# A change to a kernel

A Trainium2 kernel in raw Bass. Each change is traced through the code before it is run; then its result is given, and at the end why.

## The inputs

From the reference program:

~~~python
D_MODEL = 1024
BATCH = 1
SEQ = 512
DEPTH = 2
MEM_LEN = 256
EPS = 1e-6
ROPE_THETA = 500000.0
Q_BLOCK = 128
DIFF_HEADS = 8
DIFF_HEAD_DIM = 64
DIFF_V_DIM = 2 * DIFF_HEAD_DIM
DIFF_ROT_DIM = DIFF_HEAD_DIM // 4
DIFF_QK_WIDTH = DIFF_HEADS * 2 * DIFF_HEAD_DIM
DIFF_V_WIDTH = DIFF_HEADS * DIFF_V_DIM
DIFF_LAMBDA_STD = 0.1
MLA_HEADS = 8
MLA_Q_LORA = 512
MLA_KV_LORA = 256
MLA_NOPE_DIM = 64
MLA_ROPE_DIM = 32
MLA_V_DIM = 64
MLA_QK_DIM = MLA_NOPE_DIM + MLA_ROPE_DIM
MLA_V_WIDTH = MLA_HEADS * MLA_V_DIM
CROSS_HEADS = 4
CROSS_HEAD_DIM = 128
CROSS_WIDTH = CROSS_HEADS * CROSS_HEAD_DIM
N_BRANCHES = 3
FFN_HIDDEN = -(-8 * D_MODEL // (3 * 256)) * 256
IN_SIZES = (DIFF_QK_WIDTH, DIFF_QK_WIDTH, DIFF_V_WIDTH, MLA_Q_LORA, MLA_KV_LORA, MLA_ROPE_DIM, CROSS_WIDTH, N_BRANCHES * D_MODEL)
IN_COLS = sum(IN_SIZES)
IN_SPLIT_POINTS = tuple(sum(IN_SIZES[:j + 1]) for j in range(len(IN_SIZES) - 1))
kernel_name = "hybrid_diffattn_mla_memxattn_gated_trunk"
def setup_inputs(seed: int = 0) -> dict:
    key = jax.random.key(seed)
    ks = iter(jax.random.split(key, 32))
    def w(shape):
        return jax.random.normal(next(ks), shape, jnp.float32) * (shape[-2] ** -0.5)
    def gain(shape):
        return 1.0 + 0.02 * jax.random.normal(next(ks), shape, jnp.float32)
    x = jax.random.normal(next(ks), (BATCH, SEQ, D_MODEL), jnp.float32)
    mem = jax.random.normal(next(ks), (BATCH, MEM_LEN, D_MODEL), jnp.float32)
    offsets = jax.random.randint(next(ks), (BATCH, 1), 0, 1024, dtype=jnp.int32)
    positions = offsets + jnp.arange(SEQ, dtype=jnp.int32)[None, :]
    return {
        "x": x,
        "mem": mem,
        "positions": positions,
        "attn_norm_w": gain((DEPTH, D_MODEL)),
        "w_in": w((DEPTH, D_MODEL, IN_COLS)),
        "diff_lambda": DIFF_LAMBDA_STD * jax.random.normal(next(ks), (DEPTH, 4, DIFF_HEAD_DIM), jnp.float32),
        "diff_subln_w": gain((DEPTH, DIFF_V_DIM)),
        "w_o_diff": w((DEPTH, DIFF_V_WIDTH, D_MODEL)),
        "mla_q_norm_w": gain((DEPTH, MLA_Q_LORA)),
        "mla_w_uq": w((DEPTH, MLA_Q_LORA, MLA_HEADS * MLA_QK_DIM)),
        "mla_kv_norm_w": gain((DEPTH, MLA_KV_LORA)),
        "mla_w_ukv": w((DEPTH, MLA_KV_LORA, MLA_HEADS * (MLA_NOPE_DIM + MLA_V_DIM))),
        "w_o_mla": w((DEPTH, MLA_V_WIDTH, D_MODEL)),
        "mem_norm_w": gain((DEPTH, D_MODEL)),
        "w_mem_kv": w((DEPTH, D_MODEL, 2 * CROSS_WIDTH)),
        "w_o_cross": w((DEPTH, CROSS_WIDTH, D_MODEL)),
        "w_out": w((DEPTH, D_MODEL, D_MODEL)),
        "ffn_norm_w": gain((DEPTH, D_MODEL)),
        "w_gate_up": w((DEPTH, D_MODEL, 2 * FFN_HIDDEN)),
        "w_down": w((DEPTH, FFN_HIDDEN, D_MODEL)),
        "final_norm_w": gain((D_MODEL,)),
    }
def setup_inputs(seed=0):
    import zlib
    import numpy as np
    out = dict(_drawn_inputs(seed))
    spreads = {}
    factors = {'attn_norm_w': 2.793,
     'diff_subln_w': 4.478,
     'mla_q_norm_w': 8.0,
     'mla_kv_norm_w': 8.0,
     'mem_norm_w': 8.0,
     'ffn_norm_w': 2.901,
     'final_norm_w': 2.949}
    for name, (base, spread) in spreads.items():
        noise = np.random.default_rng([zlib.crc32(name.encode()), seed]).standard_normal(out[name].shape)
        drawn = base * np.exp(spread * noise) if base else spread * noise
        out[name] = __import__('jax').numpy.asarray(drawn.astype(out[name].dtype))
    for name, factor in factors.items():
        out[name] = (out[name] * factor).astype(out[name].dtype)
    return out
~~~

## The kernel

This version passes the check below. Parts that the changes do not touch are left out, as marked.

~~~python
import math
from contextlib import ExitStack
import numpy as np
import concourse.bass as bass
from concourse import mybir
F32 = mybir.dt.float32
F32R = mybir.dt.float32r
BF16 = mybir.dt.bfloat16
I32 = mybir.dt.int32
ACT = mybir.ActivationFunctionType
ALU = mybir.AluOpType
AX = mybir.AxisListType
P = 128
D = 1024
SEQ = 512
MEM = 256
DEPTH = 2
# ... lines 18 to 20 left out
NT = SEQ // P
NM = MEM // P
HEADS = 8
CROSS = 4
ROT_D, ROT_M = 16, 32
Q_LORA, KV_LORA = 512, 256
# ... lines 27 to 30 left out
HALF = SEQ // 2
KV_ROWS = ((0, 3), (3, 3), (6, 2))
DIFF_SCALE = 64 ** -0.5
MLA_SCALE = 96 ** -0.5
CROSS_SCALE = 128 ** -0.5
C_CKV, C_XQ = 3584, 3872
# ... lines 37 to 43 stand in the diff
GATES_N, GATES_A, GATES_Z, GATES_B, GATES_L = 0, 1, 4, 5, 19
NOPE, ROPE_M, V_M = 64, 32, 64
CAUSAL = NT * (NT + 1) // 2 * P
G_ATTN, G_FFN, G_MEM, G_Q, G_KV, G_SUB, G_LAM, G_N = 0, 8, 16, 24, 28, 30, 31, 32
GAIN_COLS = DEPTH * G_N + KD
def q_off(t):
    return P * t * (t + 1) // 2
def k_off(j):
    return P * (NT * j - j * (j - 1) // 2)
class Tally:
    def __init__(self, sem, by, before=1, **stages):
        self.sem, self.by, self.start, total = sem, by, {}, 0
        for name, (per, steps) in stages.items():
            self.start[name] = (total, per)
            total += per * steps
        self.total, self.before = total, before
    def at(self, layer, stage, step=0, k=0):
        base, per = self.start[stage]
        return layer * self.total + step * per + (self.before + base + k)
    def index(self, layer, stage, step=0, k=0):
        base, per = self.start[stage]
        return layer * self.total + step * per + (base + k)
    def end(self, layers):
        return self.before + layers * self.total
def build_trunk(nc, x, mem, x_rows, mem_rows, positions, w_in, w_ckv, diff_lambda, w_o_diff, mla_w_uq, mla_w_ukv, w_o_mla, w_mem_kv,
                w_o_cross, w_out, w_gate_up, w_down, gain_cols, out, table_scratch, x_scratch, gate_scratch, rstd_scratch):
    ctx = ExitStack()
    with ctx:
        def sem(name):
            return ctx.enter_context(nc.semaphore(name))
# ... lines 74 to 76 left out
        def here(name, shape, dt=F32):
            t = nc.alloc_sbuf_tensor_at(name, shape, dt, offset=cursor[0])
            size = int(np.prod(shape[1:])) * (2 if dt == BF16 else 4)
            cursor[0] += (size + 31) // 32 * 32
            return t
        x_at = cursor[0]
        xT = here("xT", [P, KD, SEQ])
        def over_x(name, n, dt=F32R):
# ... lines 85 to 91 stand in the diff
        h_lo = here("h_lo", [P, KD, SEQ], F32R)
        raw = [here(f"raw{s}", [P, KD * P]) for s in range(2)]
        w_hi = [here(f"w_hi{s}", [P, KD * P], F32R) for s in range(4)]
        w_lo = [here(f"w_lo{s}", [P, KD * P], F32R) for s in range(4)]
        tables_d = here("tables_d", [P, 2, SEQ])
# ... lines 97 to 108 left out
        ident = here("ident", [P, P])
        mask = here("mask", [P, 2, P])
        ones = here("ones", [P, P])
        ones_r = here("ones_r", [P, P], F32R)
# ... lines 113 to 120 stand in the diff
        pool_mark = here("pool_mark", [P, 4])
        rstd_m = here("rstd_m", [P, MEM])
        assert cursor[0] <= nc.sbuf_usable_end, (cursor[0], nc.sbuf_usable_end)
        def at(name, offset, shape, dt=F32):
            return nc.alloc_sbuf_tensor_at(name, shape, dt, offset=base + offset)
        KB = 1024
# ... lines 127 to 139 left out
        ckv_lo = at("ckv_lo", 52 * KB, [P, KVT, SEQ], F32R)
# ... lines 141 to 146 stand in the diff
        v_lo = at("v_lo", T + 22 * KB, [P, NT, P], F32R)
# ... lines 148 to 150 left out
        mqT = at("mqT", T + 32 * KB, [P, SEQ])
        mkT = at("mkT", T + 34 * KB, [P, SEQ])
# ... lines 153 to 196 left out
        score = [bank("score0"), bank("score1"), bank("score2")]
# ... lines 198 to 203 left out
        SLOTS = dict(N=(5, 1), C=(4, CROSS - 1), A=(6, 1), Z=(9, 1), B=(5, HEADS - 1), L=(5, 1), E=(8, 2), F=(4, 2), G=(4, FT // 2), H=(8, 4))
        slot_hi = Tally(sem("slot_hi"), "act", **SLOTS)
        assert sum(per * steps for per, steps in SLOTS.values()) % 4 == 0
        slot_lo = Tally(sem("slot_lo"), "pool", 2, **SLOTS)
        slot_done = Tally(sem("slot_done"), "pe", **SLOTS)
        tile_done = Tally(sem("tile_done"), "pe", Z=(9, 1))
        uq_copied = Tally(sem("uq_copied"), "act", Z=(4, 1))
        k_nope_copied = Tally(sem("k_nope_copied"), "act", Z=(4, 1))
        mv_high = Tally(sem("mv_high"), "act", Z=(4, 1))
        mv_split = Tally(sem("mv_split"), "ve", Z=(4, 1))
        mq_copied = Tally(sem("mq_copied"), "act", B=(1, HEADS))
# ... lines 215 to 221 stand in the diff
        FLIPS = dict(C=(4, CROSS), B=(7, HEADS))
# ... lines 223 to 225 left out
        ATT = dict(C=(1, CROSS), B=(2, HEADS))
        att_full = Tally(sem("att_full"), "pe", **ATT)
        att_read = Tally(sem("att_read"), "ve", **ATT)
        kv_copied = Tally(sem("kv_copied"), "ve", C=(2, CROSS))
        xq_copied = Tally(sem("xq_copied"), "ve", C=(1, CROSS))
# ... lines 231 to 247 left out
        SQ = dict(C=(1, CROSS), F=(4, 2), H=(2, 4))
        sum_high = Tally(sem("sum_high"), "act", A=(1, 1), N2=(1, 1))
        sum_split = Tally(sem("sum_split"), "ve", A=(1, 1), N2=(1, 1))
        tile_ready = Tally(sem("tile_ready"), "ve", **SQ)
        sq_done = Tally(sem("sq_done"), "act", **SQ)
        sq_added = Tally(sem("sq_added"), "ve", 2, **SQ)
# ... lines 254 to 259 left out
        kv_rooted = Tally(sem("kv_rooted"), "act", A=(2, 1))
# ... lines 261 to 268 stand in the diff
        NORM = dict(A=(QT + KVT, 1), F=(4, 2), H=(2, 4))
# ... lines 270 to 305 left out
        y_scaled = [sem("y_scaled0"), sem("y_scaled1")]
# ... lines 307 to 313 stand in the diff
            kv_squared, kv_meaned, kv_rooted, kv_ready, kv_flipped, a_squared, inv_ready, p_scaled, a_added, a_high, a_split, pair_ready, pair_hi, pair_lo, gl_ready, memh_hi, memh_lo,
# ... lines 315 to 318 left out
        def ring(stage, s, e=0):
            first, per = slot_done.start[stage]
            return (first + e * per + s) % 4
        def of_head(n, k):
            return ("Z", 0, (8, 0, 7)[k]) if n == 0 else ("B", n - 1, (0, 1, 3)[k])
        V, Q, K = range(3)
        def flip_of(h, k):
# ... lines 326 to 331 stand in the diff
# ... lines 332 to 336 left out
        def _(sp):
# ... lines 338 to 462 left out
            def low(s):
                for c in range(0, KD * P, 2 * P):
                    cols = slice(c, c + 2 * P)
                    ins = g.tensor_tensor(w_lo[s][:, cols], raw[s % 2][:, cols], w_hi[s][:, cols].bitcast(F32), ALU.subtract)
                ins.then_inc(slot_lo.sem, 1)
# ... lines 468 to 477 left out
        def _(pe):
# ... lines 479 to 528 left out
            def split_sum(split, read, hi, lo):
                pe.wait_ge(sum_split.sem, split)
                pe.wait_ge(ssq_read.sem, read)
                mm(ssq[:, :], ones_r[:, :], hi[:, :], start=True, stop=False)
                mm(ssq[:, :], ones_r[:, :], lo[:, :], start=False, stop=True).then_inc(ssq_full.sem, 1)
# ... lines 534 to 551 stand in the diff
                if part == 0:
                    pe.wait_ge(prob_ready.sem, prob_ready.at(l, "B", h, n + 1))
                fills = ((0,), (1,)) if part == 0 else ((2, 3),)
                for f, js in enumerate(fills):
# ... lines 556 to 563 left out
                pe.wait_ge(flip_read.sem, flip_read.at(l, "B", h, 7))
                pe.wait_ge(att_read.sem, att_read.at(l, "B", h, 1))
                product([(att[:, j * P:SEQ], v_hi[:, j, :], v_lo[:, j, :], pt_hi[:, k_off(j):k_off(j) + SEQ - j * P],
                          pt_lo[:, k_off(j):k_off(j) + SEQ - j * P]) for j in range(NT)]).then_inc(att_full.sem, 1)
            def latent_attend(l, h):
                pe.wait_ge(flip_read.sem, flip_read.at(l, "B", h, 4))
                pe.wait_ge(att_read.sem, att_read.at(l, "B", h))
                for j in range(NT):
                    cols = slice(k_off(j), k_off(j) + SEQ - j * P)
# ... lines 573 to 576 left out
                pe.wait_ge(v_copied.sem, v_copied.at(l, "B", h, 1))
# ... lines 578 to 595 left out
            def latent_keys(l, banks):
                width = KV_LORA + ROPE_M
                pe.wait_ge(exp_done.sem, exp_done.at(l, "B", 0))
                pe.wait_ge(flip_read.sem, flip_read.at(l, "B", 0))
                for s, (k0, n) in enumerate(KV_ROWS):
                    w = ring("A", 3 + s)
                    pe.wait_ge(slot_lo.sem, slot_lo.at(l, "A", 0, 4 + s))
                    for t, b in enumerate(banks):
                        c = slice(t * P, (t + 1) * P)
                        for k in range(n):
                            o, m, first = b[:, 0:width], slice(k * width, (k + 1) * width), k0 + k == 0
# ... lines 607 to 619 left out
            def value_tiles(l, s, banks):
                w = ring("Z", s)
                pe.wait_ge(slot_lo.sem, slot_lo.at(l, "Z", 0, s + 1))
                for t, b in enumerate(banks):
                    pe.wait_ge(k_nope_copied.sem, k_nope_copied.at(l, "Z", 0, t + 1))
                    c = slice(t * P, (t + 1) * P)
                    product([(b[:, :], ckv_hi[:, k, c], ckv_lo[:, k, c], w_hi[w][:, 512 * k:512 * k + 512], w_lo[w][:, 512 * k:512 * k + 512])
                             for k in range(KVT)]).then_inc((tile_done if t < 3 else slot_done).sem, 1)
            def head_squares(l, h):
                pe.wait_ge(a_split.sem, a_split.at(l, "B", h, 1))
                mm(proj[1][:, :], ones_r[:, :], sq_hi[:, :], start=True, stop=True).then_inc(ssq_full.sem, 1)
# ... lines 631 to 637 stand in the diff
                    return ring("B", s, h)
                unit(l, "B", h, 0, 0, (gate_copied, gate_copied.at(l, "B", h)) if h else (diff_ready, diff_ready.at(l, "B", 0, 2)),
                     KD, h_rhs, w=w(0)).then_inc(slot_done.sem, 1)
                if h:
# ... lines 642 to 653 stand in the diff
                causal_flip(l, h, 1, 0)
                unit(l, "B", h, 4, 0, (gate_copied, gate_copied.at(l, "B", h, 1)), 4, h_rhs, stop=False, w=w(4))
                causal_flip(l, h, 1, 1)
                unit(l, "B", h, 4, 0, None, 4, lambda k: h_rhs(k + 4), first=4 * P, start=False, w=w(4)).then_inc(slot_done.sem, 1)
# ... lines 658 to 660 left out
            def last_head(l, h):
                def gate(i, b, free):
                    unit(l, "L", 0, i, b, free, KD, h_rhs).then_inc(slot_done.sem, 1)
                gate(0, 0, (gate_copied, gate_copied.at(l, "L")))
# ... lines 665 to 675 stand in the diff
                causal_flip(l, h, 1, 0)
                unit(l, "L", 0, 4, 0, (gate_copied, gate_copied.at(l, "L", 0, 3)), 4, h_rhs, stop=False)
                causal_flip(l, h, 1, 1)
                unit(l, "L", 0, 4, 0, None, 4, lambda k: h_rhs(k + 4), first=4 * P, start=False).then_inc(slot_done.sem, 1)
                causal_attend(l, h)
                pe.wait_ge(exp_done.sem, exp_done.at(l, "B", h + 1))
# ... lines 682 to 698 left out
                pe.wait_ge(kv_copied.sem, kv_copied.at(l, "C", i, 1))
                pe.wait_ge(xq_copied.sem, xq_copied.at(l, "C", i, 1))
                pe.wait_ge(exp_done.sem, exp_done.at(l, "C", i))
# ... lines 702 to 706 left out
                pe.wait_ge(prob_ready.sem, prob_ready.at(l, "C", i, 1))
# ... lines 708 to 713 left out
                pe.wait_ge(flip_read.sem, flip_read.at(l, "C", i, 4))
                pe.wait_ge(att_read.sem, att_read.at(l, "C", i))
# ... lines 716 to 718 left out
                pe.wait_ge(kv_copied.sem, kv_copied.at(l, "C", i, 2))
# ... lines 720 to 723 left out
                unit(l, "C", i, 0, 0, (kv_copied, kv_copied.at(l, "C", i + 1)), KD, h_rhs).then_inc(slot_done.sem, 1)
# ... lines 725 to 729 left out
                unit(l, "C", i, 3, 1, (kv_copied, kv_copied.at(l, "C", i + 1, 1)), KD, h_rhs).then_inc(slot_done.sem, 1)
# ... lines 731 to 763 left out
                pe.wait_ge(sq_added.sem, sq_added.at(l, "C"))
# ... lines 765 to 784 left out
                    project_mem(l, "C", i, 1, 1, (tile_ready, tile_ready.at(l, "C", i + 1)))
# ... lines 786 to 795 left out
                    pe.wait_ge(flip_read.sem, flip_read.at(l, "C", i, 2))
# ... lines 797 to 813 left out
                query_tiles(l, 3, (proj[1], att), ((diff_ready, diff_ready.at(l, "B", 0, 1)), (mla_ready, mla_ready.at(l, "Z", 0, 2))))
# ... lines 815 to 819 left out
                pe.wait_ge(ssq_read.sem, ssq_read.at(l, "B", 0))
# ... lines 821 to 849 left out
                                pe.wait_ge(ssq_read.sem, ssq_read.at(l, "B", HEADS))
# ... lines 851 to 931 left out
        def _(act):
            sc = nc.scalar
# ... lines 934 to 958 left out
            def exps(l, stage, step, n, k, p, scale):
                _, bias, total, _ = stat[k]
                act.wait_ge(bias_ready.sem, bias_ready.at(l, stage, step, n + 1))
                for t in range(NT):
                    if stage == "C":
                        src, dst = score[t // 2][:, (t % 2) * MEM:(t % 2 + 1) * MEM], p[:, t * MEM:(t + 1) * MEM]
                    else:
                        b, c = {3: (0, 0), 2: (1, 0), 0: (1, 384), 1: (2, 0)}[t]
# ... lines 967 to 972 stand in the diff
            def causal_high(l, h, n, part):
                k = 1 + 3 * n
                if part == 0:
                    act.wait_ge(att_full.sem, att_full.at(l, "B", h, n))
# ... lines 977 to 981 left out
                act.wait_ge(att_full.sem, att_full.at(l, "B", h))
# ... lines 983 to 1004 left out
            def squares(l, stage, step, k, src):
                act.wait_ge(tile_ready.sem, tile_ready.at(l, stage, step, k + 1))
                act.wait_ge(sq_added.sem, sq_added.at(l, stage, step, k))
                scale = (Q_LORA if stage == "C" else D) ** -0.5
# ... lines 1009 to 1021 left out
                act.wait_ge(diff_ready.sem, diff_ready.at(l, "B", h, 1))
                copy(q1[0:64, :], mid[0:64, :]).then_inc(qk_hi.sem, 1)
                copy(q2[64:P, :], mid[64:P, :]).then_inc(qk_hi.sem, 1)
            def key_high(l, h):
                act.wait_ge(diff_ready.sem, diff_ready.at(l, "B", h, 2))
                copy(k1[0:64, :], mid[0:64, :]).then_inc(qk_hi.sem, 1)
                copy(k2[64:P, :], mid[64:P, :]).then_inc(qk_hi.sem, 1)
                copy(k1[64:P, :], mid[0:64, :]).then_inc(qk_hi.sem, 1)
                copy(k2[0:64, :], mid[64:P, :]).then_inc(qk_hi.sem, 1)
            def outs_high(l, k):
                copy(outs_hi[:, k, :], outs[:, k, :]).then_inc(outs_split_hi.sem, 1)
            def att_mla(l, h):
                act.wait_ge(att_full.sem, att_full.at(l, "B", h, 1))
                copy(att_low[0:V_M, :], att[V_M:2 * V_M, :]).then_inc(low_copied.sem, 1)
            def att_square(l, h):
                act.wait_ge(att_full.sem, att_full.at(l, "B", h, 2))
                act.wait_ge(ssq_full.sem, ssq_full.at(l, "B", h))
# ... lines 1039 to 1049 stand in the diff
                copy(sq_hi[0:64, :], a_sq[0:64, :]).then_inc(a_high.sem, 1)
            def head(l, h):
                n = h + 1
                exps(l, "B", h, 0, "m", p_a, MLA_SCALE)
                split_ahead(l, "B", h, 0, h)
                if h:
                    rms(l, "B", h - 1, 0, proj[1])
# ... lines 1057 to 1072 stand in the diff
                att_mla(l, h)
# ... lines 1074 to 1083 left out
            def last_head(l, h):
                exps(l, "B", h, 0, "m", p_a, MLA_SCALE)
                split_ahead(l, "L", 0, 0)
                rms(l, "B", h - 1, 0, proj[1])
                copy_gate(l, "L", 0, 0, 0, 0)
# ... lines 1089 to 1106 stand in the diff
                    act.wait_ge(gate_stored[b].sem, gate_stored[b].at(l, "L"))
                act.wait_ge(gate_n_stored.sem, gate_n_stored.at(l, "N", 0, 16))
                act.wait_ge(mla_ready.sem, mla_ready.at(l, "B", h, 1))
                act.wait_ge(mq_copied.sem, mq_copied.at(l, "B", h, 1))
                for e in range(2):
                    load_gates(l, 0, e)
                store_gate(l, "L", 0, 2, GATES_L + 2)
# ... lines 1114 to 1120 stand in the diff
                causal_high(l, h, 1, 1)
                outs_high(l, SPLIT[11])
                act.wait_ge(att_read.sem, att_read.at(l, "B", h, 1))
                outs_high(l, SPLIT[12])
# ... lines 1125 to 1133 left out
                exps(l, "C", i, 0, "m", p_a, CROSS_SCALE)
            def cross_high(l, i):
                act.wait_ge(att_full.sem, att_full.at(l, "C", i))
# ... lines 1137 to 1139 left out
                act.wait_ge(att_full.sem, att_full.at(l, "C", i))
# ... lines 1141 to 1195 left out
                    act.wait_ge(tile_ready.sem, tile_ready.at(l, "C"))
# ... lines 1197 to 1298 left out
                act.wait_ge(att_read.sem, att_read.at(l, "B", HEADS))
# ... lines 1300 to 1370 left out
            for half in range(2):
                cols, pair_t, t = slice(half * HALF, (half + 1) * HALF), slice(2 * half, 2 * half + 2), 2 * half + 1
# ... lines 1373 to 1386 left out
        def _(ve):
# ... lines 1388 to 1395 left out
            def chain(ins):
                state["n"] += 1
                ins.then_inc(vec_step.sem, 1)
                ve.wait_ge(vec_step.sem, state["origin"] + state["n"])
# ... lines 1400 to 1403 left out
            def rope(dst, src, rows, cos, sin, mask, last):
                ve.wait_ge(last[0].sem, last[1])
# ... lines 1406 to 1408 left out
                return v.tensor_tensor(dst[rows, :], mid[rows, :], rot[rows, :], ALU.add)
            def query_low(l, h):
                for k, (q, hi, lo) in enumerate(((q1, slice(0, 64), slice(64, P)), (q2, slice(64, P), slice(0, 64)))):
                    ve.wait_ge(qk_hi.sem, qk_hi.at(l, "B", h, k + 1))
# ... lines 1413 to 1419 stand in the diff
                    ins = v.tensor_tensor(k_lo[rows, :], mid[rows, :], k[rows, :].bitcast(F32), ALU.subtract)
                ins.then_inc(qk_split.sem, 1)
            def maxima(l, stage, step, n, k, scale):
                top, bias, _, _ = stat[k]
                if stage == "B":
                    for b, (c, tiles) in enumerate(((3 * P, 1), (2 * P, 2), (P, 1))):
                        ve.wait_ge(score_full.sem, score_full.at(l, stage, step, 3 * n + b + 1))
                        s = score[b][:, c:c + tiles * P]
                        ins = v.tensor_tensor(s, s, mask[:, 0:tiles, :].rearrange("p a n -> p (a n)"), ALU.add)
                    chain(ins)
                for t in (range(NT) if stage == "C" else (3, 2, 0, 1)):
                    if stage == "C":
                        src = score[t // 2][:, (t % 2) * MEM:(t % 2 + 1) * MEM]
                    else:
                        b, c = {3: (0, 0), 2: (1, 0), 0: (1, 384), 1: (2, 0)}[t]
                        src = score[b][:, c:c + (t + 1) * P]
                    if stage == "C" and t % 2 == 0:
                        ve.wait_ge(score_full.sem, score_full.at(l, stage, step, t // 2 + 1))
# ... lines 1438 to 1450 stand in the diff
                    ins = v.tensor_scalar(s, s, inv[:, t:t + 1], None, ALU.mult)
                return ins
            def flip_low(l, stage, step, k, dst, src, hi):
                ve.wait_ge(flip_hi.sem, flip_hi.at(l, stage, step, k + 1))
                v.tensor_tensor(dst, src, hi.bitcast(F32), ALU.subtract).then_inc(flip_read.sem, 1)
# ... lines 1456 to 1486 left out
                ve.wait_ge(low_copied.sem, low_copied.at(l, "B", h, 1))
                v.tensor_tensor(outs[half_of(h), 8 + h // 2, :], att[0:V_M, :], att_low[0:V_M, :], ALU.add).then_inc(att_read.sem, 1)
            def out_qk(l, h, which, b, last=None):
                stage, step, s = of_head(h, which)
                ve.wait_ge(slot_done.sem, slot_done.at(l, stage, step, s + 1))
                last = last or (qk_split, qk_split.at(l, "B", h, 1 if which == K else 0))
# ... lines 1493 to 1501 left out
            def norm(l, stage, k0, src, gain, n, hi, lo):
                def low(k):
                    ve.wait_ge(pair_hi.sem, pair_hi.at(l, stage, 0, k0 + k + 1))
                    v.tensor_tensor(lo[:, k, :], pair[:, (k0 + k) % 2, :], hi[:, k, :].bitcast(F32), ALU.subtract).then_inc(pair_lo.sem, 1)
# ... lines 1506 to 1513 left out
            def add_square(l, stage, step, k, acc):
                ve.wait_ge(sq_done.sem, sq_done.at(l, stage, step, k + 1))
                v.tensor_tensor(acc[:, :], acc[:, :], square[:, :], ALU.add).then_inc(sq_added.sem, 1)
                ve.wait_ge(sq_added.sem, sq_added.at(l, stage, step, k + 1))
            def sum_lo_rest(high, dst, src, hi):
                ve.wait_ge(sum_high.sem, high)
                v.tensor_tensor(dst[:, :], src[:, :], hi[:, :].bitcast(F32), ALU.subtract).then_inc(sum_split.sem, 1)
            def outs_low(l, k):
# ... lines 1522 to 1533 stand in the diff
                v.tensor_tensor(a_sq[0:64, :], a_sq[0:64, :], sq_up[0:64, :], ALU.add).then_inc(a_added.sem, 1)
            def square_low(l, h):
                ve.wait_ge(a_high.sem, a_high.at(l, "B", h, 1))
                v.tensor_tensor(sq_hi[64:P, :], a_sq[0:64, :], sq_hi[0:64, :].bitcast(F32), ALU.subtract).then_inc(a_split.sem, 1)
            def out_diff(l, h):
                ve.wait_ge(rms_ready.sem, rms_ready.at(l, "B", h, 1))
                v.scalar_tensor_tensor(one(outs, h), att[:, :], gl[:, G_SUB:G_SUB + 1], rstd[:, :], ALU.mult, ALU.mult).then_inc(att_read.sem, 1)
            def head(l, h):
                n = h + 1
                begin(l, "B", h)
# ... lines 1544 to 1558 stand in the diff
                if h:
# ... lines 1560 to 1569 left out
            def last_head(l, h):
# ... lines 1571 to 1582 stand in the diff
                    outs_low(l, k)
                causal_low(l, h, 1, 0)
                for k in SPLIT[9:11]:
# ... lines 1586 to 1616 left out
                ve.wait_ge(att_full.sem, att_full.at(l, "C", i, 1))
# ... lines 1618 to 1743 left out
            for l in range(DEPTH):
# ... lines 1745 to 1795 left out
                for k in range(KVT):
                    ve.wait_ge(pair_hi.sem, pair_hi.at(l, "A", 0, QT + k + 1))
                    v.scalar_tensor_tensor(ckv_lo[:, k, :], score[1 + k][:, :], gl[:, G_KV + k:G_KV + k + 1], ckv_hi[:, k, :].bitcast(F32),
                                           ALU.mult, ALU.subtract).then_inc(pair_lo.sem, 1)
# ... lines 1800 to 1807 stand in the diff
                out_qk(l, 0, K, proj[0], (mla_ready, mla_ready.at(l, "Z", 0, 3)))
                key_low(l, 0, lambda: out_v(l, 0, 1))
                maxima(l, "B", 0, 0, "m", MLA_SCALE)
# ... lines 1811 to 1911 left out
        for first, name in ((G_ATTN, "attn_norm_w"), (G_FFN, "ffn_norm_w"), (G_MEM, "mem_norm_w"), (G_Q, "mla_q_norm_w"),
                            (G_KV, "mla_kv_norm_w"), (G_SUB, "diff_subln_w")):
# ... lines 1914 to 1916 left out
    for first, rows in layout.items():
# ... lines 1918 to 1920 left out
    widths.update(w_ckv=KV_LORA + ROPE_M, mla_w_ukv=HEADS * NOPE)
# ... lines 1922 to 1955 left out
~~~

## The check

Each version is built for the chip and then run in the instruction-level simulator with its race detector on. The run must end, and the outputs must be finite and agree with the reference within bounds. A version can fail by a data race, a semaphore race, a deadlock, NaN or inf, wrong values, a read of memory that it has not written, or a refusal by the build. The simulator fills memory that was never written with NaN and refuses most reads of bytes that still belong to an earlier tile. The race detector takes semaphore waits and drains, with what follows from them, as order. Queue order serves between TensorE's matmuls and transposes, except in the row-tile case below; on another engine it does not order a compute instruction's write after an earlier compute instruction's read, whatever the distance. It also counts as data races, when nothing orders them, two engines on one PSUM bank and 32-partition quadrant, reads included; two matmuls from different row tiles of one tiling mode into one bank and quadrant; and two Pool instructions in which different Q7 cores both read or both write the same 16 partitions, the cores being counted from each operand's start partition. A wait on an engine's compute instruction covers its earlier compute instructions. Most reads of SBUF or PSUM bytes last written under another tensor's name are refused, padding included.

## Change 1, to the kernel above

~~~diff
--- before.py
+++ after.py
@@ -37,7 +37,7 @@
 T_DQ, T_DK, T_DV, T_CQ, T_XQ, T_GATE = 0, 8, 16, 24, 28, 32
 MASKED = -3.0e38
 LN_EXP = "natural_log_exp_and_others"
-SPLIT = (0, 1, 2, 3, 4, 5, 8, 9, 10, 6, 12, 13, 11, 14, 15, 7)
+SPLIT = (0, 1, 2, 3, 4, 5, 8, 9, 6, 10, 12, 13, 11, 14, 15, 7)
 AHEAD = 3
 WARM = 14
 GATES = 3 * KD
@@ -85,7 +85,7 @@
             return nc.alloc_sbuf_tensor_at(name, [P, SEQ], dt, offset=x_at + n * SEQ * 4)
         q1, q2 = over_x("q1_hi_lo", 0), over_x("q2_lo_hi", 1)
         k1, k2 = over_x("k1_hi_hi", 2), over_x("k2_hi_hi", 3)
-        k1_lo, k2_lo = over_x("k1_lo_zero", 4), over_x("k2_zero_lo", 5)
+        k_lo = over_x("k1_lo_k2_lo", 4)
         gate_out = [over_x(f"gate_out{b}", 6 + b, F32) for b in range(2)]
         h_at = cursor[0]
         h_hi = here("h_hi", [P, KD, SEQ], F32R)
@@ -113,8 +113,8 @@
         gains = here("gains", [P, P])
         gl = here("gl", [P, G_N])
         stat = {k: [here(f"{n}_{k}", [P, NT]) for n in ("top", "bias", "total", "inv")]
-                for k in ("m", "d1", "d2")}
-        lam_scale = here("lam_scale", [P, NT])
+                for k in ("m", "long", "short")}
+        lam_scale = {k: here(f"lam_scale_{k}", [P, NT]) for k in ("long", "short")}
         rstd_n, rstd_n2, kv_mean, kv_scale = (here(n, [P, NT]) for n in ("rstd_n", "rstd_n2", "kv_mean", "kv_scale"))
         warm = here("warm", [P, 1])
         eps = here("eps", [P, 1])
@@ -141,6 +141,7 @@
         T = 56 * KB
         p_a = at("p_a", T, [P, CAUSAL])
         p_b = at("p_b", T + 5 * KB, [P, CAUSAL])
+        p_c = at("p_c", 53 * KB, [P, 6 * P])
         pt_hi = at("pt_hi", T + 10 * KB, [P, CAUSAL], F32R)
         pt_lo = at("pt_lo", T + 15 * KB, [P, CAUSAL], F32R)
         v_hi = at("v_hi", T + 20 * KB, [P, NT, P], F32R)
@@ -215,7 +216,8 @@
         low_copied = Tally(sem("low_copied"), "act", B=(1, HEADS))
         om_done = Tally(sem("om_done"), "pe", E=(4, 2))
         SETS = dict(C=(1, CROSS), B=(3, HEADS))
-        score_full = Tally(sem("score_full"), "pe", C=(2, CROSS), B=(9, HEADS))
+        score_full = Tally(sem("score_full"), "pe", C=(2, CROSS), B=(8, HEADS))
+        lower_done = Tally(sem("lower_done"), "pe", B=(1, HEADS))
         bias_ready = Tally(sem("bias_ready"), "ve", **SETS)
         exp_done = Tally(sem("exp_done"), "act", C=(4, CROSS), B=(12, HEADS))
         prob_ready = Tally(sem("prob_ready"), "ve", C=(1, CROSS), B=(2, HEADS))
@@ -261,8 +263,8 @@
         kv_ready = Tally(sem("kv_ready"), "ve", Z=(NT, 1))
         kv_flipped = Tally(sem("kv_flipped"), "pe", Z=(3, 1))
         a_squared = Tally(sem("a_squared"), "act", B=(2, HEADS))
-        inv_ready = Tally(sem("inv_ready"), "ve", B=(1, HEADS))
-        p_scaled = Tally(sem("p_scaled"), "act", B=(1, HEADS))
+        inv_ready = Tally(sem("inv_ready"), "ve", B=(2, HEADS))
+        p_scaled = Tally(sem("p_scaled"), "act", B=(2, HEADS))
         a_added = Tally(sem("a_added"), "ve", B=(1, HEADS))
         a_high = Tally(sem("a_high"), "act", B=(1, HEADS))
         a_split = Tally(sem("a_split"), "ve", B=(1, HEADS))
@@ -307,7 +309,7 @@
         vec_step = Tally(sem("vec_step"), "ve", N1=(4, 1), C=(2, CROSS), A=(1, 1), P=(14, 1), B=(13, HEADS - 1), L=(7, 1),
                          E=(4, 2), N2=(4, 1), G=(2, FT // 2))
         tallies = [
-            sq_done, sq_added, sum_high, sum_split, slot_hi, slot_done, tile_done, uq_copied, k_nope_copied, mv_high, mv_split, mq_copied, low_copied, om_done, score_full, bias_ready,
+            sq_done, sq_added, sum_high, sum_split, slot_hi, slot_done, tile_done, uq_copied, k_nope_copied, mv_high, mv_split, mq_copied, low_copied, om_done, score_full, lower_done, bias_ready,
             exp_done, prob_ready, flip_full, flip_hi, flip_read, att_full, att_read, kv_copied,
             mla_ready, diff_ready, qk_hi, qk_split, x_stored, x_loaded, mem_loaded, xq_copied, v_copied, gate_copied, *gate_stored, gate_n_stored,
             *gate_loaded, gate_scaled, ssq_full, ssq_read, rms_ready, tile_ready, rstd_done, rstd_stored, rstd_loaded, kv_done,
@@ -326,6 +328,16 @@
             return flip[(7 * h + k) % 2]
         def half_of(h):
             return slice(64 * (h % 2), 64 * (h % 2) + 64)
+        def map_tiles(part):
+            if part == "long":
+                return ((score[0][:, 0:512], 0, 3), (score[1][:, 0:512], 1, 3), (score[2][:, 0:256], 0, 1), (score[2][:, 256:512], 1, 1))
+            return ((score[0][:, 0:384], 0, 2), (score[0][:, 384:512], 0, 0), (score[1][:, 0:384], 1, 2), (score[1][:, 384:512], 1, 0))
+        def map_home(part, second, t):
+            if not second:
+                return p_b[:, q_off(t):q_off(t) + (t + 1) * P]
+            if part == "short":
+                return p_a[:, q_off(t):q_off(t) + (t + 1) * P]
+            return p_c[:, 0:512] if t == 3 else p_c[:, 512:768]
         def rope_of(h):
             return slice(ROPE_M * (h % 4), ROPE_M * (h % 4) + ROPE_M)
         def start_counts(engine, by):
@@ -534,18 +546,35 @@
             def flip_bank(l, stage, step, k):
                 pe.wait_ge(flip_read.sem, flip_read.at(l, stage, step, k - 1) if stage == "B" or k else flip_read.at(l, stage, step, 0))
                 return flip_of(step, k) if stage == "B" else flip[k % 2]
-            def causal_scores(l, h, n):
-                pe.wait_ge(exp_done.sem, exp_done.at(l, "B", h, 4 * n))
+            def map_scores(l, h, part):
+                pe.wait_ge(exp_done.sem, exp_done.at(l, "B", h, 4 if part == "long" else 6))
+                upper, lower = slice(0, 64), slice(64, P)
+                for n, (o, second, t) in enumerate(map_tiles(part)):
+                    q, k = ((q1, k1), (q2, k2))[second]
+                    opens = n != 3 if part == "long" else n % 2 == 0
+                    mm(o, q[:, t * P:(t + 1) * P], k[:, 0:(t + 1) * P], start=opens, stop=False)
+                def low(b, c, second, t, k0, width, stop):
+                    rows, q = (lower, q2) if second else (upper, q1)
+                    return mm(score[b][:, c:c + width], q[rows, t * P:(t + 1) * P], k_lo[rows, k0:k0 + width], start=False, stop=stop)
+                if part == "long":
+                    low(2, 256, 1, 1, 0, 256, False).then_inc(lower_done.sem, 1)
+                    low(0, 0, 0, 3, 0, 512, True).then_inc(score_full.sem, 1)
+                    low(1, 0, 1, 3, 0, 512, True).then_inc(score_full.sem, 1)
+                    pe.wait_ge(lower_done.sem, lower_done.at(l, "B", h, 1))
+                    low(2, 0, 0, 1, 0, 256, True).then_inc(score_full.sem, 1)
+                else:
+                    for t, c, last in ((2, 0, False), (0, 384, True)):
+                        for second in range(2):
+                            ins = low(second, c, second, t, 0, (t + 1) * P, last)
+                            if last:
+                                ins.then_inc(score_full.sem, 1)
+            def causal_scores(l, h):
+                pe.wait_ge(exp_done.sem, exp_done.at(l, "B", h))
                 for b, group in enumerate(((3,), (2, 0), (1,))):
                     for t in group:
                         o = score[b][:, 384 * (t == 0):384 * (t == 0) + (t + 1) * P]
                         cols = slice(t * P, (t + 1) * P)
-                        if n == 0:
-                            ins = mm(o, mqT[0:96, cols], mkT[0:96, 0:(t + 1) * P], start=t != 0, stop=t == group[-1])
-                        else:
-                            q, k, k_lo = ((q1, k1, k1_lo), (q2, k2, k2_lo))[n - 1]
-                            mm(o, q[:, cols], k[:, 0:(t + 1) * P], start=t != 0, stop=False)
-                            ins = mm(o, q[:, cols], k_lo[:, 0:(t + 1) * P], start=False, stop=t == group[-1])
+                        ins = mm(o, mqT[0:96, cols], mkT[0:96, 0:(t + 1) * P], start=t != 0, stop=t == group[-1])
                     ins.then_inc(score_full.sem, 1)
             def causal_flip(l, h, n, part):
                 p, k0 = (p_a, 1) if n == 0 else (p_b, 4)
@@ -631,7 +660,7 @@
             def latent_scores(l, h):
                 pe.wait_ge(mla_ready.sem, mla_ready.at(l, "B", h, 1))
                 pe.wait_ge(mq_copied.sem, mq_copied.at(l, "B", h, 1))
-                causal_scores(l, h, 0)
+                causal_scores(l, h)
             def head(l, h):
                 n = h + 1
                 def w(s):
@@ -642,12 +671,12 @@
                     pe.wait_ge(diff_ready.sem, diff_ready.at(l, "B", h, 2))
                     head_squares(l, h - 1)
                 pe.wait_ge(qk_split.sem, qk_split.at(l, "B", h, 2))
-                causal_scores(l, h, 1)
+                map_scores(l, h, "long")
                 causal_flip(l, h, 0, 0)
                 unit(l, "B", h, 1, 1, (ssq_read, ssq_read.at(l, "B", h)) if h else (v_copied, v_copied.at(l, "B", 0, 1)),
                      KD, h_rhs, w=w(1)).then_inc(slot_done.sem, 1)
                 causal_flip(l, h, 0, 1)
-                causal_scores(l, h, 2)
+                map_scores(l, h, "short")
                 unit(l, "B", h, 2, 0, (v_copied, v_copied.at(l, "B", n, 1)), KD, h_rhs, w=w(2)).then_inc(slot_done.sem, 1)
                 latent_attend(l, h)
                 unit(l, "B", h, 3, 1, (diff_ready, diff_ready.at(l, "B", n, 1)), KD, h_rhs, w=w(3)).then_inc(slot_done.sem, 1)
@@ -665,11 +694,11 @@
                 pe.wait_ge(diff_ready.sem, diff_ready.at(l, "B", h, 2))
                 head_squares(l, h - 1)
                 pe.wait_ge(qk_split.sem, qk_split.at(l, "B", h, 2))
-                causal_scores(l, h, 1)
+                map_scores(l, h, "long")
                 causal_flip(l, h, 0, 0)
                 gate(1, 1, (ssq_read, ssq_read.at(l, "B", h)))
                 causal_flip(l, h, 0, 1)
-                causal_scores(l, h, 2)
+                map_scores(l, h, "short")
                 gate(2, 0, (gate_copied, gate_copied.at(l, "L", 0, 1)))
                 latent_attend(l, h)
                 gate(3, 1, (gate_copied, gate_copied.at(l, "L", 0, 2)))
@@ -967,6 +996,12 @@
                         src, dst = score[b][:, c:c + (t + 1) * P], p[:, q_off(t):q_off(t) + (t + 1) * P]
                     sc.activation(dst, src, ACT.Exp, bias=bias[:, t:t + 1], scale=scale,
                                   accum_out=total[:, t:t + 1]).then_inc(exp_done.sem, 1)
+            def map_exps(l, h, part):
+                _, bias, total, _ = stat[part]
+                act.wait_ge(bias_ready.sem, bias_ready.at(l, "B", h, 2 if part == "long" else 3))
+                for c, (src, second, t) in enumerate(map_tiles(part)):
+                    sc.activation(map_home(part, second, t), src, ACT.Exp, bias=bias[:, c:c + 1], scale=DIFF_SCALE,
+                                  accum_out=total[:, c:c + 1]).then_inc(exp_done.sem, 1)
             def flip_high(l, stage, step, k, dst, src):
                 act.wait_ge(flip_full.sem, flip_full.at(l, stage, step, k + 1))
                 copy(dst, src).then_inc(flip_hi.sem, 1)
@@ -1039,11 +1074,12 @@
                 act.wait_ge(att_read.sem, att_read.at(l, "B", h, 1))
                 sc.activation(a_sq[0:64, :], att[0:64, :], ACT.Square, scale=float(P) ** -0.5).then_inc(a_squared.sem, 1)
                 sc.activation(sq_up[0:64, :], att[64:P, :], ACT.Square, scale=float(P) ** -0.5).then_inc(a_squared.sem, 1)
-            def scale_first(l, h):
-                act.wait_ge(inv_ready.sem, inv_ready.at(l, "B", h, 1))
-                for t in range(NT):
-                    s = p_b[:, q_off(t):q_off(t) + (t + 1) * P]
-                    ins = sc.activation(s, s, ACT.Copy, scale=stat["d1"][3][:, t:t + 1])
+            def scale_first(l, h, part):
+                act.wait_ge(inv_ready.sem, inv_ready.at(l, "B", h, 1 if part == "long" else 2))
+                for c, (_, second, t) in enumerate(map_tiles(part)):
+                    if not second:
+                        s = map_home(part, 0, t)
+                        ins = sc.activation(s, s, ACT.Copy, scale=stat[part][3][:, c:c + 1])
                 ins.then_inc(p_scaled.sem, 1)
             def att_sum_high(l, h):
                 act.wait_ge(a_added.sem, a_added.at(l, "B", h, 1))
@@ -1057,16 +1093,17 @@
                 query_rows(l, n)
                 causal_high(l, h, 0, 0)
                 act.wait_ge(flip_full.sem, flip_full.at(l, "B", h))
-                exps(l, "B", h, 1, "d1", p_b, DIFF_SCALE)
+                map_exps(l, h, "long")
                 split_ahead(l, "B", h, 1, h)
                 causal_high(l, h, 0, 1)
-                scale_first(l, h)
+                scale_first(l, h, "long")
                 if h:
                     act.wait_ge(att_read.sem, att_read.at(l, "B", h))
                     outs_high(l, h - 1)
                 act.wait_ge(flip_full.sem, flip_full.at(l, "B", h, 4))
-                exps(l, "B", h, 2, "d2", p_a, DIFF_SCALE)
+                map_exps(l, h, "short")
                 split_ahead(l, "B", h, 2, h)
+                scale_first(l, h, "short")
                 query_high(l, n)
                 copy_gate(l, "B", h, 2, 0, 0)
                 split_ahead(l, "B", h, 3, h)
@@ -1089,18 +1126,20 @@
                 causal_high(l, h, 0, 0)
                 store_gate(l, "L", 0, 0, GATES_L)
                 act.wait_ge(flip_full.sem, flip_full.at(l, "B", h))
-                exps(l, "B", h, 1, "d1", p_b, DIFF_SCALE)
+                map_exps(l, h, "long")
                 split_ahead(l, "L", 0, 1)
                 copy_gate(l, "L", 0, 1, 1, 1)
                 causal_high(l, h, 0, 1)
                 split_ahead(l, "L", 0, 2)
-                scale_first(l, h)
+                scale_first(l, h, "long")
                 act.wait_ge(flip_full.sem, flip_full.at(l, "B", h, 4))
-                exps(l, "B", h, 2, "d2", p_a, DIFF_SCALE)
+                map_exps(l, h, "short")
                 store_gate(l, "L", 0, 1, GATES_L + 1)
+                scale_first(l, h, "short")
                 copy_gate(l, "L", 0, 2, 0, 2)
                 split_ahead(l, "L", 0, 3)
                 att_mla(l, h)
+                act.wait_ge(att_read.sem, att_read.at(l, "B", h))
                 for k in SPLIT[6:9]:
                     outs_high(l, k)
                 for b in range(2):
@@ -1114,7 +1153,6 @@
                 causal_high(l, h, 1, 0)
                 copy_gate(l, "L", 0, 3, 1, 3)
                 split_ahead(l, "L", 0, 4)
-                act.wait_ge(att_read.sem, att_read.at(l, "B", h))
                 for k in SPLIT[9:11]:
                     outs_high(l, k)
                 store_gate(l, "L", 0, 3, GATES_L + 3)
@@ -1413,7 +1451,7 @@
                     ins = v.tensor_tensor(q[lo, :], mid[hi, :], q[hi, :].bitcast(F32), ALU.subtract)
                 ins.then_inc(qk_split.sem, 1)
             def key_low(l, h, between=None):
-                for n, (k, k_lo, rows) in enumerate(((k1, k1_lo, slice(0, 64)), (k2, k2_lo, slice(64, P)))):
+                for n, (k, rows) in enumerate(((k1, slice(0, 64)), (k2, slice(64, P)))):
                     if n and between:
                         between()
                     ve.wait_ge(qk_hi.sem, qk_hi.at(l, "B", h, 3 if n == 0 else 6))
@@ -1438,13 +1476,33 @@
                     ins = v.tensor_reduce(top[:, t:t + 1], src, AX.X, ALU.max)
                 chain(ins)
                 v.tensor_scalar(bias[:, :], top[:, :], -scale, None, ALU.mult).then_inc(bias_ready.sem, 1)
+            def map_maxima(l, h, part):
+                top, bias, _, _ = stat[part]
+                full = 3 if part == "long" else 6
+                if part == "long":
+                    ve.wait_ge(score_full.sem, score_full.at(l, "B", h, full + 1))
+                    v.tensor_tensor(score[0][:, 384:512], score[0][:, 384:512], mask[:, 0, :], ALU.add)
+                    ve.wait_ge(score_full.sem, score_full.at(l, "B", h, full + 3))
+                    v.tensor_tensor(score[1][:, 384:512], score[1][:, 384:512], mask[:, 0, :], ALU.add)
+                    halves = score[2][:, :].rearrange("p (a n) -> p a n", a=2)
+                    chain(v.tensor_tensor(halves[:, :, 128:256], halves[:, :, 128:256], mask[:, :, :], ALU.add))
+                else:
+                    ve.wait_ge(score_full.sem, score_full.at(l, "B", h, full + 2))
+                    for b in range(2):
+                        s = score[b][:, 256:512]
+                        ins = v.tensor_tensor(s, s, mask[:, :, :].rearrange("p a n -> p (a n)"), ALU.add)
+                    chain(ins)
+                for c, (src, _, _) in enumerate(map_tiles(part)):
+                    ins = v.tensor_reduce(top[:, c:c + 1], src, AX.X, ALU.max)
+                chain(ins)
+                v.tensor_scalar(bias[:, :], top[:, :], -DIFF_SCALE, None, ALU.mult).then_inc(bias_ready.sem, 1)
             def invert(l, stage, step, n, k):
                 _, _, total, inv = stat[k]
                 ve.wait_ge(exp_done.sem, exp_done.at(l, stage, step, 4 * (n + 1)))
                 chain(v.reciprocal(inv[:, :], total[:, :]))
-            def invert_first(l, h):
-                ve.wait_ge(exp_done.sem, exp_done.at(l, "B", h, 8))
-                v.reciprocal(stat["d1"][3][:, :], stat["d1"][2][:, :]).then_inc(inv_ready.sem, 1)
+            def invert_maps(l, h, part):
+                ve.wait_ge(exp_done.sem, exp_done.at(l, "B", h, 8 if part == "long" else 12))
+                v.reciprocal(stat[part][3][:, :], stat[part][2][:, :]).then_inc(inv_ready.sem, 1)
             def normalise(p, inv, off, size):
                 for t in range(NT):
                     s = p[:, off(t):off(t) + size(t)]
@@ -1522,12 +1580,14 @@
                 ve.wait_ge(outs_split_hi.sem, outs_split_hi.at(l, "E", 0, SPLIT.index(k) + 1))
                 v.tensor_tensor(outs_lo[:, k, :], outs[:, k, :], outs_hi[:, k, :].bitcast(F32), ALU.subtract).then_inc(outs_split.sem, 1)
             def both_maps(l, h):
-                invert(l, "B", h, 2, "d2")
-                chain(v.tensor_scalar(lam_scale[:, :], stat["d2"][3][:, :], gl[:, G_LAM:G_LAM + 1], None, ALU.mult))
-                ve.wait_ge(p_scaled.sem, p_scaled.at(l, "B", h, 1))
-                for t in range(NT):
-                    s = slice(q_off(t), q_off(t) + (t + 1) * P)
-                    ins = v.scalar_tensor_tensor(p_b[:, s], p_a[:, s], lam_scale[:, t:t + 1], p_b[:, s], ALU.mult, ALU.add)
+                for n, part in enumerate(("long", "short")):
+                    ve.wait_ge(inv_ready.sem, inv_ready.at(l, "B", h, n + 1))
+                    chain(v.tensor_scalar(lam_scale[part][:, :], stat[part][3][:, :], gl[:, G_LAM:G_LAM + 1], None, ALU.mult))
+                    ve.wait_ge(p_scaled.sem, p_scaled.at(l, "B", h, n + 1))
+                    for c, (_, second, t) in enumerate(map_tiles(part)):
+                        if second:
+                            first = map_home(part, 0, t)
+                            ins = v.scalar_tensor_tensor(first, map_home(part, 1, t), lam_scale[part][:, c:c + 1], first, ALU.mult, ALU.add)
                 ins.then_inc(prob_ready.sem, 1)
             def square_add(l, h):
                 ve.wait_ge(a_squared.sem, a_squared.at(l, "B", h, 2))
@@ -1544,15 +1604,16 @@
                 invert(l, "B", h, 0, "m")
                 normalise(p_a, stat["m"][3], q_off, lambda t: (t + 1) * P).then_inc(prob_ready.sem, 1)
                 out_v(l, n, 0)
-                maxima(l, "B", h, 1, "d1", DIFF_SCALE)
+                map_maxima(l, h, "long")
                 if h:
                     out_diff(l, h - 1)
                 causal_low(l, h, 0, 0)
-                invert_first(l, h)
+                invert_maps(l, h, "long")
                 latent_rows(l, n)
                 causal_low(l, h, 0, 1)
-                maxima(l, "B", h, 2, "d2", DIFF_SCALE)
+                map_maxima(l, h, "short")
                 out_qk(l, n, Q, proj[1])
+                invert_maps(l, h, "short")
                 both_maps(l, h)
                 query_low(l, n)
                 att_mla(l, h)
@@ -1571,12 +1632,13 @@
                 begin(l, "L")
                 invert(l, "B", h, 0, "m")
                 normalise(p_a, stat["m"][3], q_off, lambda t: (t + 1) * P).then_inc(prob_ready.sem, 1)
-                maxima(l, "B", h, 1, "d1", DIFF_SCALE)
+                map_maxima(l, h, "long")
                 out_diff(l, h - 1)
                 causal_low(l, h, 0, 0)
                 causal_low(l, h, 0, 1)
-                invert_first(l, h)
-                maxima(l, "B", h, 2, "d2", DIFF_SCALE)
+                invert_maps(l, h, "long")
+                map_maxima(l, h, "short")
+                invert_maps(l, h, "short")
                 both_maps(l, h)
                 att_mla(l, h)
                 for k in SPLIT[6:9]:
@@ -1800,8 +1862,6 @@
                 ve.wait_ge(kv_flipped.sem, kv_flipped.at(l, "Z", 0, 3))
                 ve.wait_ge(mla_ready.sem, mla_ready.at(l, "Z", 0, 2))
                 rope(mkT, score[0], slice(64, 96), cos_m, sin_m, SHUF_M, (qk_split, qk_split.at(l, "B", 0, 1))).then_inc(mla_ready.sem, 1)
-                v.memset(k1_lo[64:P, :].bitcast(F32), 0.0)
-                v.memset(k2_lo[0:64, :].bitcast(F32), 0.0)
                 latent_rows(l, 0)
                 for t, b in enumerate(latent_bank):
                     latent_value_low(l, t, b)
~~~

### Trace

1. The hunks, in order.
- `SPLIT`: tiles 6 and 10 change places.
- `k1_lo`, `k2_lo` merge into `k_lo`, slot 4 over `xT`.
- `stat` keys renamed; `lam_scale` becomes two `[P, 4]` tiles (32 bytes more).
- `p_c`, `[P, 768]` fp32, at 53 KB.
- `score_full` 9 to 8 per head; `lower_done` new; `inv_ready`, `p_scaled` 2 per head.
- `map_tiles`, `map_home`: bank columns and SBUF homes.
- TensorE `map_scores`: 64-row matmuls into `score[0..2]`, called in `head` and `last_head`.
- ScalarE `map_exps`, `scale_first` per part; the `att_read` wait in `last_head` moves up.
- VectorE `key_low`, `map_maxima`, `invert_maps`, `both_maps`; two memsets removed.

2. Low products. `q1[0:64]` and `q2[64:P]` hold the high parts. `key_low` writes `k_lo[0:64]` from `k1` and `k_lo[64:P]` from `k2`. `low` pairs `q1[upper]` with `k_lo[upper]` and `q2[lower]` with `k_lo[lower]`, which equals the old product without the zero rows. Both halves are written under the new name before `pe.wait_ge(qk_split.sem, qk_split.at(l, "B", h, 2))`. Both operands start on the same partition, 0 or 64; the Trainium skill ("TensorE: Matmul & The Clock Gate") allows row positions at 0, 32, 64 and 96. On float32r with 64 rows the Trainium skill does not say. The memsets carried no wait or increment.

3. Do two row tiles meet in one bank? The Trainium skill ("PSUM — Partial Sum Buffer") states that different row tiles must be kept out of one bank at the same time by software. Bank 0 receives only upper rows and bank 1 only lower rows, in both parts. Bank 2 receives lower (`low(2, 256, 1, ...)`) and then upper (`low(2, 0, 0, ...)`). Between them stands `pe.wait_ge(lower_done.sem, lower_done.at(l, "B", h, 1))`, with values 2, 5 and 9 for h = 0, 3 and 7 of layer 0, each met by that head's single increment. Upper of head h against lower of head h+1: `exp_done.at(l, "B", h+1, 4)` follows `bias_ready`, which follows the wait for `score_full` count 6 of head h. Both directions are ordered.

4. Accumulation bits. The same page says `first_mm` clears the bits of the whole bank, and a later matmul overwrites where the bit is clear. Long: n = 0, 1, 2 open banks 0, 1, 2; n = 3 overwrites bank 2 columns 256:512 with `start=False`. Short: n = 0 and 2 open banks 0 and 1; n = 1 and 3 overwrite 384:512. Every `low` adds onto columns just written, and no `start=True` falls between.

5. `score_full` per head: latent 1 to 3, long 4 (bank 0), 5 (bank 1), 6 (bank 2), short 7 and 8; total 8, as declared. `map_maxima` waits `full + 1` = 4 before touching bank 0, while TensorE writes only banks 1 and 2 of the three. It waits 6 before banks 1 and 2, and 8 for short. Diagonals: t = 3 at 384:512, t = 1 at 128:256 of each half, and for short 256:384 (t = 2) with 384:512 (t = 0). Both mask planes served as diagonals in the old two-tile add, so they fit.

6. Can short scores overwrite unread banks? `exp_done` counts: latent 1 to 4, long 5 (bank 0), 6 (bank 1), 7 and 8 (bank 2), short 9 to 12. Short waits for 6 and writes only banks 0 and 1; ScalarE then reads bank 2 alone. VectorE's reads precede `bias_ready`, which `map_exps` waits for at 2 and 3. The next `causal_scores` waits count 12. No bank is shared by two engines.

7. `vec_step`: each `map_maxima` chains twice, like `maxima` in stage B. `both_maps` chained in `invert` and for `lam_scale`; now it chains once per part. The constants 13 and 7 hold.

8. Statistics. `invert_maps` waits 8 or 12 before reading `total`. `both_maps` reads `inv` after waiting on its own `inv_ready` at 1 and 2. `scale_first` scales columns c = 0, 2 (long) and c = 0, 1 (short), the first-map tiles, and `p_scaled` orders `both_maps` behind it. The next head's reciprocal waits on exps that ScalarE issues after `scale_first`, and chains lie between it and VectorE's own reads. `p_b` gets t = 3, 1, 2, 0, all four tiles, before `prob_ready`. `p_a` gets t = 2, 0 after `flip_full.at(l, "B", h, 4)`, and only those are read.

9. `p_c` spans 54272 to 57344 bytes, ending where `p_a` begins and lying inside `ckv_lo` (52 to 56 KB if `KVT` is 256 / 128 = 2). Is `ckv_lo` still live? The printed reader is `value_tiles`, stage Z, on TensorE. The first `p_c` write waits `bias_ready`, hence `score_full` 6 of head 0, which covers earlier TensorE instructions. The call site of `value_tiles` is left out. All 768 columns are written before `both_maps` reads them. The write of head h+1 waits on a `bias_ready` issued after `both_maps` of head h. In layer 1 the loop over `k` rewrites all of `ckv_lo` under its own name, with chains after the last `p_c` read.

10. `SPLIT`. `SPLIT[6:9]` is now 8, 9, 6. Tile 6 comes from `out_diff(l, 6)`, whose increment is the value `att_read.at(l, "B", 7)`; the moved wait stands directly before that loop. `out_diff` needs only `rms_ready`, which ScalarE gives earlier in its queue, so no cycle forms. Tile 10 was written in heads 4 and 5. Its `outs_high` now follows `causal_high(l, h, 1, 0)`, whose flips TensorE issues after the `prob_ready` wait, so it falls after the last read of `p_c`; tile 11 comes later still. The addresses of `outs_hi` and `outs_lo` are left out. `outs_low` takes its count from `SPLIT.index(k)`, which tracks the new order.

11. New blocking points. `scale_first(l, h, "short")` waits `inv_ready` 2. VectorE reaches it after `out_qk(l, n, Q, proj[1])`, which needs unit 1, issued before short scores, and after exp count 12, issued before the wait. `query_high` overwrites `q1`, `q2` after the short exps, hence after `score_full` 8. `key_low` for the next head follows the same count on VectorE. The SBUF total cannot be formed; growth is 32 bytes.

12. Weighing. Counts, bank use and values agree in every traced place, and no fault was found. The riskiest new access is the upper-row matmul into `score[2]` after the lower-row one, closed by the `lower_done` wait. Remaining exposure lies in the unprinted overlays near 53 KB and in the build's handling of 64-row float32r operands. The version is expected to pass.

Verdict before the run: it passes the check (chance of passing: 75 in 100).

### Result

The version passed the check. It also gave the right result on a Trainium2 chip.

## Why change 1 passed

A near version failed with a data race:

~~~text
PsumBankConflict: PSUM bank conflict (core 0): PE WRITE(score2) and the earlier PE WRITE(score2) both use PSUM bank 4, partitions 0-31, and nothing orders them: the earlier instruction is PE instruction #960 and engine PE is only synchronized with PE instructions through #930. PSUM collision: two Tensor Engine matmuls from different row tiles (stationary operands at SBUF partitions 64 and 0, tiling mode 64x128) write the same PSUM bank quadrant (partitions 0-127 and 0-127) without ordering. The PE array runs different row tiles of one tiling mode concurrently; on trn2 this is NRT error 1004 (PSUM_COLLISION) at 4 or more fp32 columns per matmul and silently wrong sums at 1-2 columns.
[cut]
~~~

From that version to this one:

~~~diff
--- before.py
+++ after.py
@@ -218,4 +218,5 @@
         SETS = dict(C=(1, CROSS), B=(3, HEADS))
         score_full = Tally(sem("score_full"), "pe", C=(2, CROSS), B=(8, HEADS))
+        lower_done = Tally(sem("lower_done"), "pe", B=(1, HEADS))
         bias_ready = Tally(sem("bias_ready"), "ve", **SETS)
         exp_done = Tally(sem("exp_done"), "act", C=(4, CROSS), B=(12, HEADS))
@@ -309,5 +310,5 @@
                          E=(4, 2), N2=(4, 1), G=(2, FT // 2))
         tallies = [
-            sq_done, sq_added, sum_high, sum_split, slot_hi, slot_done, tile_done, uq_copied, k_nope_copied, mv_high, mv_split, mq_copied, low_copied, om_done, score_full, bias_ready,
+            sq_done, sq_added, sum_high, sum_split, slot_hi, slot_done, tile_done, uq_copied, k_nope_copied, mv_high, mv_split, mq_copied, low_copied, om_done, score_full, lower_done, bias_ready,
             exp_done, prob_ready, flip_full, flip_hi, flip_read, att_full, att_read, kv_copied,
             mla_ready, diff_ready, qk_hi, qk_split, x_stored, x_loaded, mem_loaded, xq_copied, v_copied, gate_copied, *gate_stored, gate_n_stored,
@@ -557,10 +558,9 @@
                     return mm(score[b][:, c:c + width], q[rows, t * P:(t + 1) * P], k_lo[rows, k0:k0 + width], start=False, stop=stop)
                 if part == "long":
-                    low(0, 0, 0, 3, 0, 256, False)
-                    low(2, 256, 1, 1, 0, 256, False)
-                    low(0, 256, 0, 3, 256, 256, True).then_inc(score_full.sem, 1)
-                    low(1, 0, 1, 3, 0, 256, False)
+                    low(2, 256, 1, 1, 0, 256, False).then_inc(lower_done.sem, 1)
+                    low(0, 0, 0, 3, 0, 512, True).then_inc(score_full.sem, 1)
+                    low(1, 0, 1, 3, 0, 512, True).then_inc(score_full.sem, 1)
+                    pe.wait_ge(lower_done.sem, lower_done.at(l, "B", h, 1))
                     low(2, 0, 0, 1, 0, 256, True).then_inc(score_full.sem, 1)
-                    low(1, 256, 1, 3, 256, 256, True).then_inc(score_full.sem, 1)
                 else:
                     for t, c, last in ((2, 0, False), (0, 384, True)):
~~~

The riskiest place is `score[2]` in the long part of `map_scores`. Two 64-row matmuls write it: `low(2, 256, 1, 1, 0, 256, False)`, stationary rows from partition 64, and `low(2, 0, 0, 1, 0, 256, True)`, from partition 0. The Trainium skill ("PSUM — Partial Sum Buffer") states that different row tiles may not access one bank at the same time and that software must order them. The message gives the same rule, with error 1004 at 4 or more fp32 columns; these matmuls write 256. Disjoint columns do not help.

The order comes from `.then_inc(lower_done.sem, 1)` on the lower matmul and `pe.wait_ge(lower_done.sem, lower_done.at(l, "B", h, 1))` before the upper one, value h + 2 in layer 0. Banks 0 and 1 each take one row tile among the `low` calls and need no such wait.

The near version had no `lower_done`; only two matmuls, into banks 0 and 1, lay between the pair. Its message names `score2`, stationary operands at partitions 64 and 0 and mode 64x128, which fits these two calls; #960 is likely the lower one. That version on a chip: not run. Before the change the low products spanned all 128 rows with zeroed halves, so no second row tile existed.

The trace in hindsight. Step 3 decided it, naming the lower-then-upper pair in bank 2 and the `lower_done` wait; 2, 5 and 9 recount correctly. Its "only upper rows" holds among the 64-row `low` matmuls. Step 5 took the mask contents from the old two-tile add, since the lines that fill `mask` are not printed. Step 9 assumed `KVT` = 2 and an unprinted call site of `value_tiles`; step 10 lacked the addresses of `outs_hi` and `outs_lo`. The pass settles the overlay at 53 KB for the check, and the build and the chip run settle the doubt about 64-row float32r operands in this kernel.

To carry over. When a change narrows full-height matmuls to partition slices, list for each PSUM bank the start partitions of the stationary operands that write it. Any two different row tiles of one tiling mode in one bank and quadrant need a semaphore increment and a TensorE wait, or an explicit TensorE drain, between them, even on disjoint columns.
